# A change to a kernel

A Trainium2 kernel in raw Bass. Each change is traced through the code before it is run; then its result is given, and at the end why.

## The inputs

From the reference program:

~~~python
D_MODEL = 2048
BATCH = 1
SEQ = 256
DEPTH = 1
GLA_HEADS = 4
GLA_DK = 256
GLA_DV = 512
GLA_GATE_RANK = 16
GLA_GATE_TEMP = 16.0
GLA_CHUNK = 64
DSA_HEADS = 16
DSA_HEAD_DIM = 128
IDX_HEADS = 16
IDX_DIM = 64
DSA_TOPK = 256
DSA_QBLOCK = 128
MEM_LEN = 256
XATTN_HEADS = 4
XATTN_HEAD_DIM = D_MODEL // XATTN_HEADS
PEER_HEADS = 8
PEER_NKEYS = 128
PEER_NEXPERTS = PEER_NKEYS * PEER_NKEYS
PEER_KEY_DIM = 256
PEER_HALF = PEER_KEY_DIM // 2
PEER_TOPK = 16
PEER_BLOCK = 64
ROPE_THETA = 10000.0
RMS_EPS = 1e-6
IN_WIDTHS = (
    GLA_HEADS * GLA_DK,
    GLA_HEADS * GLA_DK,
    GLA_HEADS * GLA_DV,
    GLA_HEADS * GLA_DV,
    GLA_GATE_RANK,
    DSA_HEADS * DSA_HEAD_DIM,
    DSA_HEAD_DIM,
    DSA_HEAD_DIM,
    IDX_HEADS * IDX_DIM,
    IDX_DIM,
    IDX_HEADS,
    D_MODEL,
    D_MODEL,
)
IN_DIM = sum(IN_WIDTHS)
kernel_name = "hybrid_gla_dsa_peer_block"
_drawn_inputs = setup_inputs
def setup_inputs(seed: int = 0) -> dict:
    key = jax.random.key(seed)
    ks = jax.random.split(key, 24)
    f32 = jnp.float32
    D = D_MODEL
    L = DEPTH
    def nrm(k, shape, scale):
        return jax.random.normal(k, shape, f32) * scale
    def gain(k, shape):
        return 1.0 + 0.02 * jax.random.normal(k, shape, f32)
    return {
        "x": nrm(ks[0], (BATCH, SEQ, D), 1.0),
        "mem": nrm(ks[1], (BATCH, MEM_LEN, D), 1.0),
        "positions": jnp.broadcast_to(jnp.arange(SEQ, dtype=jnp.int32), (BATCH, SEQ)),
        "norm_mix_g": gain(ks[2], (L, D)),
        "w_in": nrm(ks[3], (L, D, IN_DIM), D ** -0.5),
        "gla_gate_w2": nrm(ks[4], (L, GLA_GATE_RANK, GLA_HEADS * GLA_DK), GLA_GATE_RANK ** -0.5),
        "gla_gate_b": nrm(ks[5], (L, GLA_HEADS * GLA_DK), 0.1),
        "gla_head_norm_g": gain(ks[6], (L, GLA_HEADS, GLA_DV)),
        "w_proj_gla": nrm(ks[7], (L, GLA_HEADS * GLA_DV, D), (GLA_HEADS * GLA_DV) ** -0.5),
        "w_proj_dsa": nrm(ks[8], (L, DSA_HEADS * DSA_HEAD_DIM, D), (DSA_HEADS * DSA_HEAD_DIM) ** -0.5),
        "w_out": nrm(ks[9], (L, D, D), D ** -0.5),
        "norm_x_g": gain(ks[10], (L, D)),
        "norm_mem_g": gain(ks[11], (L, D)),
        "w_xq": nrm(ks[12], (L, D, XATTN_HEADS * XATTN_HEAD_DIM), D ** -0.5),
        "w_xk": nrm(ks[13], (L, D, XATTN_HEADS * XATTN_HEAD_DIM), D ** -0.5),
        "w_xv": nrm(ks[14], (L, D, XATTN_HEADS * XATTN_HEAD_DIM), D ** -0.5),
        "w_xo": nrm(ks[15], (L, XATTN_HEADS * XATTN_HEAD_DIM, D), (XATTN_HEADS * XATTN_HEAD_DIM) ** -0.5),
        "norm_ffn_g": gain(ks[16], (L, D)),
        "peer_wq": nrm(ks[17], (L, D, PEER_HEADS * PEER_KEY_DIM), D ** -0.5),
        "peer_sub_keys": nrm(ks[18], (L, PEER_HEADS, 2, PEER_NKEYS, PEER_HALF), PEER_HALF ** -0.5),
        "peer_u": nrm(ks[19], (L, PEER_NEXPERTS, D), D ** -0.5),
        "peer_v": nrm(ks[20], (L, PEER_NEXPERTS, D), 0.5),
        "norm_final_g": gain(ks[21], (D,)),
    }
def setup_inputs(seed=0):
    import zlib
    import numpy as np
    out = dict(_drawn_inputs(seed))
    spreads = {}
    factors = {'gla_head_norm_g': 2.787,
     'norm_x_g': 4.819,
     'norm_mem_g': 3.886,
     'norm_final_g': 7.622,
     'norm_ffn_g': 5.867}
    for name, (base, spread) in spreads.items():
        noise = np.random.default_rng([zlib.crc32(name.encode()), seed]).standard_normal(out[name].shape)
        drawn = base * np.exp(spread * noise) if base else spread * noise
        out[name] = jnp.asarray(drawn.astype(out[name].dtype))
    for name, factor in factors.items():
        out[name] = (out[name] * factor).astype(out[name].dtype)
    return out
~~~

## The kernel

This version passes the check below. Parts that the changes do not touch are left out, as marked.

~~~python
from contextlib import ExitStack, contextmanager
import numpy as np
import concourse.bass as bass
from concourse import mybir
F32 = mybir.dt.float32
F32R = mybir.dt.float32r
BF16 = mybir.dt.bfloat16
I32 = mybir.dt.int32
U32 = mybir.dt.uint32
ALU = mybir.AluOpType
ACT = mybir.ActivationFunctionType
AX = mybir.AxisListType
P = 128
T = 256
TT = T // P
D = 2048
KT = D // P
# ... lines 18 to 21 left out
GLA_H, DK, DV, RANK = 4, 256, 512, 16
GATE_TEMP = 16.0
DSA_H, DH, IDX_H, IDX_D = 16, 128, 16, 64
TOPK = min(256, T // 4)
XH, XD = 4, D // 4
PEER_H, NKEYS, PTOP = 8, 128, 16
# ... lines 28 to 30 left out
VCOLS = D // 2
LATE = tuple(range(GROUPS - 4, GROUPS))
EARLY = LATE[0]
STEPS = 2 * NKEYS
PER_BATCH = 2 * BATCH
LATE_ROWS = 2 * PTOP * len(LATE)
LATE_ALONE = (1, 6, 11, 16, 21, 26, 31)
LATE_PAIRED = (33, 36, 38, 41, 43, 46, 48, 51, 53, 56, 58)
TILES_GROW = {48: 24}
ROWS_GROW = {len(LATE_ALONE): 8, 18: 16, 19: 16}
# ... lines 41 to 46 stand in the diff
COLS_KEPT = 4
COLS_ASIDE = 4
COLS_RINGED = 6
COLS_BY_VECTOR = 3
COLS = 6
# ... lines 52 to 54 left out
COL = {}
_at = 0
for _name, _w in (("g_q", GLA_H * DK), ("g_k", GLA_H * DK), ("g_v", GLA_H * DV), ("g_r", GLA_H * DV), ("g_low", RANK),
                  ("d_q", DSA_H * DH), ("d_k", DH), ("d_v", DH), ("i_q", IDX_H * IDX_D), ("i_k", IDX_D), ("i_w", IDX_H),
                  ("gate_a", D), ("gate_b", D)):
    COL[_name] = _at
# ... lines 61 to 79 left out
C_END = C_IOTA + NKEYS
# ... lines 81 to 90 left out
def constants():
# ... lines 92 to 94 left out
    for n, m in enumerate(LEVELS):
        c[:, C_MASK + n * P:C_MASK + (n + 1) * P] = (j // (2 * m) == i // (2 * m)) & (j % (2 * m) < m) & (i % (2 * m) >= m)
    for d, inv, sgn in ((DH, INV_D, SGN_D), (IDX_D, INV_I, SGN_I)):
# ... lines 98 to 102 left out
    c[:, C_IOTA:] = np.arange(NKEYS, dtype=np.float32)
# ... lines 104 to 106 left out
        self.eng, self.sem, self.apart, self.base, self.n = eng, sem, apart, 0, 0
# ... lines 108 to 111 left out
        for ins in steps:
# ... lines 113 to 137 left out
def hybrid_block(nc, a):
    ctx = ExitStack()
    sems = {}
    def sem(name):
        if name not in sems:
            sems[name] = ctx.enter_context(nc.semaphore(name))
        return sems[name]
    base = (nc.sbuf_base + 63) // 64 * 64
    K = 1024
    def sb(name, shape, at, dt=F32):
        return nc.alloc_sbuf_tensor_at("b_" + name, [P] + list(shape), dt, offset=base + int(at))[:]
    RAW, HI, LO, ACTV, ATTN, HT, SCR, MRG, WRK, SML = (0, 32 * K, 48 * K, 64 * K, 96 * K, 128 * K, 144 * K, 160 * K,
                                                       176 * K, 192 * K)
    raw = sb("raw", [2 * UQ, UK, CH], RAW)
# ... lines 152 to 157 left out
    hT = sb("hT", [KT, T], HT)
    scr = sb("scr", [KT, T], SCR)
    merged = sb("merged", [KT, T], MRG)
    xN = sb("xN", [TT, D], MRG)
    kcT = sb("kcT", [KT, T], MRG)
    vcN = sb("vcN", [TT, D], WRK)
    memN = sb("memN", [TT, D], SCR)
    memT = sb("memT", [KT, T], WRK)
    SMALLW = 3 * P + IDX_H + RANK
    ROWS = DH + IDX_H + RANK
    small_w = sb("small_w", [KT, SMALLW], ATTN)
    cos_d, sin_d, cos_i, sin_i = (sb(n, [T], WRK + k * K) for k, n in enumerate(("cos_d", "sin_d", "cos_i", "sin_i")))
    kiT = sb("kiT", [T], WRK + 4 * K)
    kdT = sb("kdT", [T], WRK + 5 * K)
    vdN = sb("vdN", [TT, DH], WRK + 6 * K)
# ... lines 173 to 176 left out
    idx_w = sb("idx_w", [TT, IDX_H], WRK + 14.5 * K)
# ... lines 178 to 201 left out
    hN = sb("hN", [TT, D], WRK)
    xnN = sb("xnN", [TT, D], HT)
    skN = sb("skN", [2 * PEER_H, P], MRG)
    skT = sb("skT", [2 * PEER_H, P], MRG + 8 * K)
    qp = sb("qp", [2, 2, T], MRG)
# ... lines 207 to 214 stand in the diff
    late_sum = sb("late_sum", [D], RAW + 64 * K)
    row_hot = sb("row_hot", [ROWS_HELD, UNIT, NKEYS], MRG)
    row_ahead = sb("row_ahead", [MADE_AHEAD, UNIT, NKEYS], SCR, BF16)
    col_ahead = [sb(f"col_ahead{n}", [UNIT, NKEYS], WRK + (8 + 2 * n) * K) for n in range(MADE_AHEAD - 4)]
    col_ring = sb("col_ring", [COLS, UNIT, NKEYS], MRG + 4 * K)
    oct_rows = sb("oct_rows", [ROWS_HELD, UNIT, NKEYS], MRG)
    oct_kept = sb("oct_kept", [COLS_KEPT, UNIT, NKEYS], SCR)
    oct_aside = sb("oct_aside", [COLS_ASIDE, UNIT, NKEYS], HT)
    oct_ring = sb("oct_ring", [COLS_RINGED, UNIT, NKEYS], MRG + 4 * K)
    e_hi = sb("e_hi", [2, BATCH, T], MRG, F32R)
    e_lo = sb("e_lo", [2, BATCH, T], MRG + 4 * K, F32R)
# ... lines 226 to 232 stand in the diff
    gains = sb("gains", [G_ROWS], s1 + K)
    g_low = sb("g_low", [T], s1 + K + 384)
    rstd = sb("rstd", [T], s1 + 2 * K + 384)
    masked = sb("masked", [TT, P], s1 + 3 * K + 384)
    sg = sb("sg", [2, 2, T], s1 + 4 * K + 384)
    low_rows = sb("low_rows", [TT, RANK], s1 + 5 * K + 384)
# ... lines 239 to 243 left out
    chosen = sb("chosen", [2, PTOP, PTOP], R + 2 * K)
# ... lines 245 to 247 left out
    tv = sb("tv", [2, PTOP], s0)
    ti = sb("ti", [2, PTOP], s0 + 128, U32)
    tif = sb("tif", [2, PTOP], s0 + 256)
    cv = sb("cv", [PTOP], s0 + 384)
    ci = sb("ci", [PTOP], s0 + 448, U32)
    cpart = sb("cpart", [2, PTOP], s0 + 512, U32)
    cpartf = sb("cpartf", [2, PTOP], s0 + 640)
# ... lines 255 to 259 left out
    stat = sb("stat", [8], s2 + 128)
# ... lines 261 to 267 left out
    assert SML + 4 * C_MASK + 4 * D <= s1 + 4 * K + 384
# ... lines 269 to 273 left out
    bank = [nc.alloc_psum_tensor(f"bank{n}", [P, 512], F32)[:] for n in range(8)]
# ... lines 275 to 285 left out
    def load_pair(sp, apart, p, sources):
        for c, (w, col) in enumerate(sources):
            rows = w.rearrange("(q k p) n -> q p k n", q=UQ, p=P)
            for q in range(UQ):
                apart(w_split, unit(p, c, q) - 2 * UQ + 1)
                sp.dma_start(raw[:, UQ * c + q], rows[q][:, :, bass.ds(col, CH)]).then_inc(w_landed[UQ * c + q], 16)
    def split_high(act, p, c, quarters=range(UQ)):
        for q in quarters:
            act.wait_ge(w_landed[UQ * c + q], p * 16 + 16)
            wait(act, units_used, unit(p, c, q) - UQ + 1)
            act.activation(w_hi[:, q], raw[:, UQ * c + q], ACT.Copy).then_inc(w_high, 1)
# ... lines 297 to 300 left out
    def multiply(pe, p, c, hi, lo, tokens_out=False, operand=None, behind=None):
        wait(pe, bank_free[c], p)
        for q in range(UQ):
# ... lines 304 to 306 left out
            for n in range(2):
                for k in range(UK):
                    kt = UK * q + k
                    for t, (x, w) in enumerate(((hi, w_hi), (lo, w_hi), (hi, w_lo))):
# ... lines 311 to 319 left out
    def multiply_twin(pe, p, c, both, tokens_out=False):
        wait(pe, bank_free[c], p)
        for q in range(UQ):
            pe.wait_ge(w_split, unit(p, c, q) + 1)
            for n in range(2):
                cols = slice(n * P, (n + 1) * P)
                for k in range(UK):
                    kt = UK * q + k
                    first, last = q == 0 and k == 0, q == UQ - 1 and k == UK - 1
                    if tokens_out:
                        wide = (both[:, 0, kt, cols], w_both[:, :, q, k, :])
                        rest = (both[:, 1, kt, cols], w_hi[:, q, k, :])
                    else:
                        wide = (w_hi[:, q, k, cols], both[:, :, kt, :])
                        rest = (w_lo[:, q, k, cols], both[:, 0, kt, :])
                    pe.matmul(twin[c][n], *wide, start=first, stop=False, skip_group_check=True)
# ... lines 336 to 353 left out
    def squares(act, src):
        for q in range(4):
            k = slice(4 * q, 4 * q + 4)
            act.activation(scr[:, k], src[:, k], ACT.Square).then_inc(sem("squares"), 1)
    def sum_tiles(dve, tag):
        dve.wait_ge(sem("squares"), NORMS[tag] + 4)
        dve.tensor_reduce(rstd, scr.rearrange("p k t -> p t k"), AX.X, ALU.add).then_inc(sem("tile_sums"), 1)
# ... lines 361 to 363 left out
    def norm_root(act, tag):
        act.wait_ge(sem("norm_sums"), nth(NORMS, tag) + 1)
        act.activation(rstd, bank[6][:, 0:T], ACT.Sqrt, scale=1.0 / D, bias=const(EPSC)).then_inc(sem("norm_root"), 1)
    def norm_scale(dve, link, tag, src, row, quarters=range(4)):
        for q in quarters:
            if tag == "x":
                factor = bank[6][:, 0:T]
            else:
                factor = rstd
                if q == 0:
                    dve.wait_ge(sem("norm_root"), nth(NORMS, tag) + 1)
                    link(dve.reciprocal(rstd, rstd))
# ... lines 376 to 381 left out
    def operand_high(act, tag, src, hi):
        for q in range(4):
            if tag in NORMED:
                normed(act, tag, q + 1)
            act.activation(hi[:, 4 * q:4 * q + 4], src[:, 4 * q:4 * q + 4], ACT.Copy).then_inc(sem("operand_high"), 1)
# ... lines 387 to 389 left out
    def operand_low(eng, tag, src, hi, lo, pool=False, quarters=range(4)):
        for q in quarters:
            if (q in LOW_BY_POOL[tag]) == pool:
                eng.wait_ge(sem("operand_high"), nth(OPERANDS, tag, 4) + q + 1)
                s = slice(4 * q, 4 * q + 4)
                eng.tensor_tensor(lo[:, s], src[:, s], hi[:, s].bitcast(F32), ALU.subtract
                                  ).then_inc(sem("operand_low_pool" if pool else "operand_low"), 1)
    def residual_high(act, i):
        act.wait_ge(bank_free[1], XO + i + 1)
        for k in range(4 * i, 4 * i + 4):
            ins = act.activation(att_hi[:, k], hT[:, k], ACT.Copy, scale=gains[:, G_FFN + k:G_FFN + k + 1])
# ... lines 401 to 414 left out
        before = nth(TURNED, tag, 8)
# ... lines 416 to 422 left out
    def copy_in(act, tag, dst, steps=range(8)):
        before = nth(TURNED, tag, 8)
        for j in steps:
            act.wait_ge(sem("turned_in"), before + j + 1)
            act.activation(dst[:, 2 * j:2 * j + 2], bank[2 + j % 4].rearrange("p (k t) -> p k t", k=2),
                           ACT.Copy).then_inc(sem("copied_in"), 1)
# ... lines 429 to 444 left out
    def make_oct_cols(eng, o, done):
        for m in range(UNIT):
            at = P + UNIT * o + m
            ins = eng.tensor_scalar(oct_cols(o)[:, m], consts[:, C_IOTA:], turned[:, 1, at:at + 1], None, ALU.is_equal)
        ins.then_inc(sem(done), 1)
    def places(count, first, grow):
        place, back = [], []
        size = first
        for n in range(count):
            size += n in grow
            place.append(n if n < first else size - 1 if n in grow else place[n - size])
# ... lines 456 to 461 stand in the diff
    def raw_half(n):
        return v_raw[tile_place[n // 2]][:, n % 2 * VCOLS:(n % 2 + 1) * VCOLS]
    def routes_in(g):
        extra = GROUPS - EARLY - 2
# ... lines 466 to 471 left out
    def late_at(n):
        ahead = LATE_ALONE + LATE_PAIRED
        first, rest = ahead[-1] + 2, LATE_ROWS - len(ahead)
# ... lines 475 to 477 left out
        return [m for m in range(len(ahead), LATE_ROWS) if first + span * (m - len(ahead)) // rest == n]
# ... lines 479 to 490 left out
    w_in = a["w_in"][0]
    def square(name):
        return a[name][0]
    block = ctx.enter_context(nc.Block())
    @block.sync
    def _(sp):
        apart = Apart(sp, w_split)
# ... lines 498 to 507 stand in the diff
            with sp.Fori(lo, hi) as i:
                load_pair(sp, apart, first + i, [(w, i * 2 * CH + col + c * CH) for c in range(2)])
        def gated(first, gate, w):
            with sp.Fori(0, 4) as i:
                load_pair(sp, apart, i * 2 + first, [(w_in, i * 2 * CH + COL[gate] + c * CH) for c in range(2)])
                load_pair(sp, apart, i * 2 + first + 1, [(w, i * 2 * CH + c * CH) for c in range(2)])
        stream(DQ, 0, 4, w_in, COL["d_q"])
        gated(GB, "gate_b", square("w_proj_dsa"))
        with sp.Fori(0, GLA_H) as h:
            load_pair(sp, apart, h * 3 + GL, [(w_in, h * DK + COL[n]) for n in ("g_q", "g_k")])
            load_pair(sp, apart, h * 3 + GL + 1, [(w_in, h * DV + COL["g_v"] + c * CH) for c in range(2)])
            load_pair(sp, apart, h * 3 + GL + 2, [(w_in, h * DV + COL["g_r"] + c * CH) for c in range(2)])
# ... lines 520 to 522 left out
        sp.wait_ge(sem("unit_spread"), HALF + 2 * (COLS_KEPT + COLS_ASIDE))
        sp.wait_ge(sem("seeded"), 1)
        v_rows = a["peer_v"][0]
        for j in range(NKEYS):
            if j == 2:
                sp.wait_ge(sem("unit_spread"), UNITS)
            if j in TILES_GROW:
                sp.wait_ge(sem("e_split"), TILES_GROW[j])
            elif j >= 3:
# ... lines 532 to 544 stand in the diff
        apart = Apart(pool, sem("keep_ready"))
        def drop_hidden(out, in_, fill, done):
            pool.affine_select(out=out[:, 0:P], in_=in_[:, 0:P], compare_op=ALU.is_ge, fill=fill, base=0,
                               pattern=[[-1, P]], channel_multiplier=1)
            pool.affine_select(out=out[:, P:3 * P], in_=in_[:, P:3 * P], compare_op=ALU.is_ge, fill=fill, base=P,
                               pattern=[[-1, T]], channel_multiplier=1).then_inc(done, 1)
        operand_low(pool, "x", scr, act_hi, act_lo, pool=True)
        pool.wait_ge(sem("idx_added"), IDX_H)
# ... lines 553 to 600 left out
        for m in range(LATE_ROWS):
# ... lines 602 to 604 left out
            elif m >= 1:
                pool.wait_ge(sem("late_used"), m - row_back[m] + 1)
# ... lines 607 to 611 left out
    def _(act):
        act.dma_start(consts, a["consts"]).then_inc(sem("consts_landed"), 16)
        for dst, src in ((gain_rows[G_MIX:G_X], a["norm_mix_g"][0].rearrange("(k p) -> k p", p=P)),
# ... lines 615 to 620 left out
            act.dma_start(dst, src).then_inc(sem("gains_landed"), 16)
        act.wait_ge(sem("ones_ready"), 1)
        act.activation(stat[:, 4:5], ones[:, 0:1], ACT.Sqrt)
        act.wait_ge(sem("consts_landed"), 16)
        act.activation(eps, const(EPSC), ACT.Copy)
        copy_in(act, "x", hT, range(5))
        act.wait_ge(sem("x_summed"), 1)
        act.activation(stat[:, 0:2], gsum[:, 0:2], ACT.Sqrt, scale=1.0 / D, bias=const(EPSC)).then_inc(sem("x_root"), 1)
        copy_in(act, "x", hT, range(5, 8))
        act.wait_ge(sem("gains_turned"), 1)
        act.activation(gains, bank[7][:, 0:G_ROWS], ACT.Copy).then_inc(sem("gains_ready"), 1)
        split_high(act, 0, 0)
        operand_high(act, "x", scr, act_hi)
        for n, tab in enumerate((sin_d, cos_d, sin_i, cos_i)):
            act.wait_ge(sem("angles"), n + 1)
            act.activation(tab, tab, ACT.Sin).then_inc(sem("tables"), 1)
        def swap_halves(src, w, done):
            for s in range(0, P, w):
                o = s ^ w
                ins = act.activation(swap[s:s + w, 0:src.shape[1]], src[o:o + w], ACT.Copy)
            ins.then_inc(done, 1)
        act.wait_ge(sem("small_done"), 3)
        operand_ready(act, "x")
        swap_halves(bank[2][:, 0:T].unsqueeze(1), IDX_D // 2, sem("small_swapped"))
        act.wait_ge(sem("small_roped"), 1)
        swap_halves(bank[3][:, 0:T].unsqueeze(1), DH // 2, sem("small_swapped"))
        rows = bank[4][:, 0:TT * ROWS].rearrange("p (t d) -> p t d", t=TT)
        act.activation(vdN, rows[:, :, 0:DH], ACT.Copy)
        act.activation(idx_w, rows[:, :, DH:DH + IDX_H], ACT.Copy, scale=IDX_H ** -0.5)
        act.activation(low_rows, rows[:, :, DH + IDX_H:], ACT.Copy).then_inc(sem("small_copied"), 1)
        def index_relu(s):
            for h in range(4 * s, 4 * s + 4):
                act.wait_ge(sem("idx_scored"), h + 1)
                wait(act, sem("idx_added"), h - 1)
                act.activation(relu[:, h % 2], bank[2 + h % 4][:, 0:3 * P], ACT.Relu, scale=IDX_D ** -0.5
                               ).then_inc(sem("idx_relued"), 1)
        def dsa_exp(j, par):
            for hh in range(2):
                n = 2 * par + hh
                act.wait_ge(sem("dsa_max"), j * 2 + hh + 1)
                for t, (lo, hi) in enumerate(((0, 1), (1, 3))):
# ... lines 662 to 664 left out
        def dsa_copy_turned(j, par):
            for hh in range(2):
                n = 2 * par + hh
                act.wait_ge(sem("dsa_turned"), j * 2 + hh + 1)
                act.activation(probs[:, n], bank[2 + n][:, 0:3 * P].rearrange("p (b t) -> p b t", b=3), ACT.Copy
                               ).then_inc(sem("dsa_probsT"), 1)
        def dsa_high(j):
            for hh in range(2):
                act.wait_ge(sem("dsa_out"), j * 2 + hh + 1)
                act.activation(att_hi[:, bass.ds(j * 2 + hh, 1)], bank[6 + hh][:, 0:T].unsqueeze(1), ACT.Copy
# ... lines 675 to 682 left out
        def swap_queries(p, c):
# ... lines 684 to 687 left out
            swap_halves(proj[c], (IDX_D if chunk_in(s, 0, FIRST_DQ - 1) and isinstance(s, int) else DH) // 2, sem("swapped"))
            if isinstance(s, int) and 1 <= s <= FIRST_DQ:
                index_relu(s - 1)
            if isinstance(s, int) and s == 1:
                act.wait_ge(sem("low_turned"), 1)
                act.activation(g_low[0:RANK], bank[7][0:RANK, 0:T], ACT.Copy).then_inc(sem("low_copied"), 1)
# ... lines 694 to 697 left out
        act.dma_start(w2[0:RANK], a["gla_gate_w2"][0]).then_inc(sem("w2_landed"), 16)
# ... lines 699 to 703 left out
        def gate_step(first, gate_evac=sigmoid_gate):
            def step(i):
                evacuating(act, split_high, i * 2 + first, gate_evac)
                evacuating(act, split_high, i * 2 + first + 1, nothing)
# ... lines 708 to 715 left out
        act.activation(ge, ge, ACT.Exp, scale=-1.0).then_inc(sem("gate_exp"), 1)
# ... lines 717 to 721 left out
        def gla_head(h):
            def level_decays(lo, hi):
                for lev in range(lo, hi):
# ... lines 725 to 728 left out
                    act.activation(e[:, :, 1], e[:, :, 1], ACT.Exp, scale=1.0 / GATE_TEMP).then_inc(sem("gla_decay"), 1)
            def evac_qk(p, c):
# ... lines 731 to 733 left out
                act.activation((qg, kg)[c], proj[c], ACT.Copy, scale=(DK ** -0.5, 1.0)[c]).then_inc(bank_free[c], 1)
            def evac_v(p, c):
                multiplied(act, p, c)
                act.activation(vg[:, :, c * CH:(c + 1) * CH], proj[c], ACT.Copy).then_inc(bank_free[c], 1)
# ... lines 738 to 756 left out
            act.activation(rstd, bank[5][:, 0:T], ACT.Sqrt, scale=1.0 / DV, bias=const(EPSC)).then_inc(sem("gla_root"), 1)
            act.wait_ge(sem("gla_gated"), h + 1)
            act.activation(att_hi[:, bass.ds(h * 4, 4)], onorm, ACT.Copy).then_inc(sem("gla_high"), 1)
# ... lines 760 to 823 left out
        for h in range(XH):
            def evac(p, c, h=h):
                multiplied(act, p, c)
                wait(act, sem("cross_scored"), h - 1)
                act.activation(qx[:, h % 2, 2 * c:2 * c + 2], proj[c], ACT.Copy).then_inc(bank_free[c], 1)
# ... lines 829 to 840 left out
        def turned_rows(i):
            for t in range(TT):
# ... lines 843 to 846 left out
                act.activation(hN[:, t, i * 512:(i + 1) * 512], b, ACT.Copy).then_inc(sem("h_rows"), 1)
# ... lines 848 to 860 left out
        def sims_out(j):
# ... lines 862 to 866 left out
            for t in range(TT):
                ins = act.activation(sims[:, t * PEER_H + j], view[:, :, t], ACT.Copy, scale=stat[:, 2 + t:3 + t])
            ins.then_inc(sem("sims_ready"), 1)
        def peer_out(j):
# ... lines 871 to 873 left out
            act.activation(qp[:, c], proj[c], ACT.Copy).then_inc(bank_free[c], 1)
        def peer_high(j, quarters):
            split_high(act, PQ + j // 2, j % 2, quarters)
        def gate_exp(g):
            act.wait_ge(sem("routed"), g + 1)
            act.activation(stat[:, 4:5], cv[:, 0:1], ACT.Copy, scale=-1.0).then_inc(sem("best_negated"), 1)
            act.wait_ge(sem("best_negated"), g + 1)
            act.activation(gates_all[:, g * PTOP:(g + 1) * PTOP], cv, ACT.Exp, bias=stat[:, 4:5],
                           accum_out=gate_sums[:, g:g + 1]).then_inc(sem("gate_exped"), 1)
        def copy_unit(u):
            act.wait_ge(sem("unit_spread"), u + 1)
            t, at = divmod(UNIT * u, P)
            act.activation(spread[:, t, :, at:at + UNIT], bank[u % 2].rearrange("p (i t) -> p i t", t=UNIT), ACT.Copy).then_inc(sem("spread_copied"), 1)
        apart_hot = Chain(act, sem("hot_step"), Apart(act, sem("consts_landed")))
        def distance(out, table, u):
            for k in range(UNIT):
                at = UNIT * u + k
                ins = act.activation(out[:, k], consts[:, C_IOTA:], ACT.Abs, scale=-1.0, bias=turned[:, table, at:at + 1])
            return ins
        def copy_octet(o):
            act.wait_ge(sem("unit_spread"), HALF + 2 * o + 2)
            for h in range(2):
                at = 2 * UNIT * o + UNIT * h
                act.activation(spread[:, 1, :, at:at + UNIT], bank[2 * (o % 2) + h].rearrange("p (i t) -> p i t", t=UNIT), ACT.Copy
                               ).then_inc(sem("spread_copied"), 1)
        def mark_unit(u):
# ... lines 900 to 903 left out
            act.activation(col_at(u), col_at(u), ACT.Relu, scale=-1.0, bias=1.0).then_inc(sem("cols_by_act"), 1)
            apart_hot(act.activation(row_ahead[:, u] if u < MADE_AHEAD else row, row, ACT.Relu, scale=-1.0, bias=1.0))
        def make_unit(u):
# ... lines 907 to 912 left out
            for k in range(UNIT):
                at = UNIT * u + k
                ins = act.activation(row[:, k], src[:, k], ACT.Copy, scale=turned[:, 2, at:at + 1])
# ... lines 916 to 918 left out
        def turn_over(n, tables):
            act.wait_ge(sem("tables_in_bank"), n + 1)
            lo, hi = tables
            act.activation(turned[:, lo:hi, 0:P], bank[0][:, 0:(hi - lo) * P].rearrange("p (n t) -> p n t", n=hi - lo), ACT.Copy
                           ).then_inc(sem("tables_turned"), 1)
            act.wait_ge(sem("tables_turned"), n + 1)
        def turn_over_octets(n, tables):
# ... lines 926 to 928 left out
            for h in range(2):
                part = slice(h * EARLY_PAIRS, (h + 1) * EARLY_PAIRS)
                ins = act.activation(turned[part, lo:hi, P:P + P // 2].rearrange("p n (o m) -> p n o m", m=UNIT),
                                     view[part, :, :, h], ACT.Copy)
# ... lines 933 to 937 left out
        def value_high(n):
            act.wait_ge(*landed(v_landed, tile_place, n // 2))
            if n >= 2:
                act.wait_ge(sem("v_high_used"), n - 1)
                act.wait_ge(sem("v_split"), n - 1)
            act.activation(v_hi[:, n % 2], raw_half(n), ACT.Copy).then_inc(sem("v_high"), 1)
        def weights_high(b):
            if b >= 2:
                act.wait_ge(sem("v_used"), PER_BATCH * (b - 1))
            hi, w = weights_of(b, e_hi)
            act.activation(hi, w, ACT.Copy).then_inc(sem("e_high"), 1)
# ... lines 949 to 952 left out
        act.activation(stat[:, 0:2], stat[:, 0:2], ACT.Sqrt, scale=1.0 / D, bias=const(EPSC)).then_inc(sem("row_root"), 1)
# ... lines 954 to 1000 left out
        for n in range(STEPS):
            value_high(n)
            if n % PER_BATCH == 2 and n // PER_BATCH + 1 < NKEYS // BATCH:
                weights_high(n // PER_BATCH + 1)
            for m in late_at(n - 2):
                if m % (2 * PTOP) == PTOP - 1:
                    act.wait_ge(sem("late_used"), m + 1)
                    act.activation(gelu, dots[:, 0:PTOP], ACT.Gelu_apprx_tanh).then_inc(sem("gelu_ready"), 1)
# ... lines 1009 to 1017 stand in the diff
        for half in range(2):
            pe.wait_ge(sem(f"x_landed{half}"), 16)
            turn_in(pe, "x", xN, range(4 * half, 4 * half + 4))
        pe.wait_ge(sem("gains_landed"), 16 * 7)
        pe.transpose(bank[7][:, 0:G_ROWS], gain_rows[0:G_ROWS], ident[0:G_ROWS, 0:G_ROWS]).then_inc(sem("gains_turned"), 1)
        pe.wait_ge(sem("x_scaled"), 1)
# ... lines 1024 to 1030 stand in the diff
            for k in range(KT):
                normed(pe, "x", k // 4 + 1)
                mm = pe.matmul(out, lhs(k), rhs(k), start=(k == 0), stop=(k == KT - 1))
# ... lines 1034 to 1039 stand in the diff
        mm.then_inc(sem("small_done"), 1)
        operand_ready(pe, "x")
        def index_scores(s):
            if s == 0:
                pe.wait_ge(sem("small_roped"), 2)
                pe.wait_ge(sem("small_copied"), 1)
                for t in range(TT):
                    mm = pe.transpose(bank[7][0:RANK, t * P:(t + 1) * P], low_rows[:, t], ident)
                mm.then_inc(sem("low_turned"), 1)
            pe.wait_ge(sem("roped"), s + 1)
            for h in range(4 * s, 4 * s + 4):
                wait(pe, sem("idx_relued"), h - 3)
                c, n, x = s % 2, h // 2 % 2, slice(IDX_D * (h % 2), IDX_D * (h % 2 + 1))
# ... lines 1053 to 1055 left out
        def dsa_logits(j, par):
            if isinstance(j, int) and j < 2:
                pe.wait_ge(sem("low_copied"), 1)
                pe.wait_ge(sem("idx_relued"), IDX_H)
# ... lines 1060 to 1102 left out
        def gated(first, lo, hi):
            def step(i):
                for c in range(2):
                    multiply(pe, i * 2 + first, c, act_hi, act_lo)
                for c in range(2):
                    project(i * 2 + first + 1, c)
            over(pe, lo, hi, step)
        pe.wait_ge(sem("w2_landed"), 16)
        for n in range(8):
            mm = pe.matmul(bank[2 + n // 2][:, (n % 2) * T:(n % 2 + 1) * T], w2[0:RANK, n * P:(n + 1) * P], g_low[0:RANK],
# ... lines 1113 to 1118 left out
        def gla_head(h):
            def scores(lo, hi):
                for lev in range(lo, hi):
# ... lines 1122 to 1126 left out
                    for blk in range(1 if lev == 0 else 2):
                        s = slice(blk * P, (blk + 1) * P)
# ... lines 1129 to 1174 left out
        def run(first, lo, hi, both, tokens_out=False):
            def step(i):
                for c in range(2):
                    multiply_twin(pe, i + first, c, both, tokens_out)
            over(pe, lo, hi, step)
# ... lines 1180 to 1305 left out
        def values(b, last=False):
            for n in range(4 * BATCH):
# ... lines 1308 to 1311 left out
                for parts, x, done in (((e_hi, e_lo), v_hi[:, v], "v_high_used"), ((e_hi,), v_lo[n % 4], "v_used")):
                    if done == "v_used":
                        pe.wait_ge(sem("v_split"), b * 4 * BATCH + n + 1)
# ... lines 1315 to 1320 left out
                    mm.then_inc(sem(done), 1)
# ... lines 1322 to 1341 left out
        pe.wait_ge(sem("late_used"), LATE_ROWS)
# ... lines 1343 to 1346 left out
    def _(dve):
        link = Chain(dve, sem("vector_step"), Apart(dve, sem("ones_ready")))
# ... lines 1349 to 1383 left out
        def rope(src, n, cos_t, sin_t, out, done, bank_done=None):
            wide = [P, n, T]
# ... lines 1386 to 1389 left out
            dve.tensor_tensor(out, rot[:, 0:n], swap[:, 0:n], ALU.add).then_inc(done, 1)
        dve.wait_ge(sem("small_swapped"), 1)
        rope(bank[2][:, 0:T].unsqueeze(1), 1, cos_i, sin_i, kiT.unsqueeze(1), sem("small_roped"))
        dve.wait_ge(sem("small_swapped"), 2)
        rope(bank[3][:, 0:T].unsqueeze(1), 1, cos_d, sin_d, kdT.unsqueeze(1), sem("small_roped"))
# ... lines 1395 to 1493 left out
        link(dve.scalar_tensor_tensor(out=gz.rearrange(flat), in0=gz.rearrange(flat), scalar=0.0, in1=ge.rearrange(flat),
                                      op0=ALU.min, op1=ALU.subtract))
# ... lines 1496 to 1503 left out
        def gla_head(h):
# ... lines 1505 to 1522 left out
            def levels_added(lo, hi):
                for lev in range(lo, hi):
# ... lines 1525 to 1529 left out
                    m = (mask(lev - 1) if lev < 8 else ident).unsqueeze(1).broadcast_to([P, 2, P])
# ... lines 1531 to 1536 left out
                    ins = dve.tensor_tensor(attn[:, 0:3:2], attn[:, 0:3:2], masked, ALU.add)
# ... lines 1538 to 1555 left out
            link(dve.reciprocal(rstd, rstd))
# ... lines 1557 to 1569 left out
        def merge_a(i):
            def evac(p, c):
# ... lines 1572 to 1574 left out
                dve.tensor_tensor(m, m, sg[:, c], ALU.add).then_inc(bank_free[c], 1)
# ... lines 1576 to 1591 left out
        def halves_added(done, c, out):
            dve.wait_ge(sem("half_copied"), done)
            for n in range(2):
                ins = dve.tensor_tensor(out(n), out(n), twin[c][n][:, 1], ALU.add)
            ins.then_inc(bank_free[c], 1)
        def residual_added(p, c, i):
            multiplied(dve, p, c)
            r = [hT[:, 4 * i + 2 * c + n] for n in range(2)]
            link(*[dve.tensor_tensor(r[n], r[n], twin[c][n][:, 1], ALU.add) for n in range(2)])
            for n in range(2):
                ins = dve.tensor_tensor(r[n], r[n], twin[c][n][:, 0], ALU.add)
# ... lines 1603 to 1627 left out
        def cross_probs(h):
            n = 2 * (h % 2)
            dve.wait_ge(sem("cross_exp"), h + 1)
            link(dve.reciprocal(prec[:, n:n + 2], psums[:, n:n + 2]))
# ... lines 1632 to 1634 left out
        def cross_low(h):
            dve.wait_ge(sem("cross_high"), h + 1)
            for n in range(2):
                o = slice(4 * h + 2 * n, 4 * h + 2 * n + 2)
# ... lines 1639 to 1656 left out
        def norm_rows(t):
            if t == 0:
                dve.wait_ge(sem("ffn_gain_landed"), 16 * TT)
            link(dve.scalar_tensor_tensor(out=xnN[:, t], in0=hN[:, t], scalar=stat[:, 2 + t:3 + t], in1=xnN[:, t], op0=ALU.mult,
                                          op1=ALU.mult))
        def top16(step, *rows):
            step(*[dve.max(v[:, 0:8], src) for v, i, src, rest in rows])
            step(*[dve.max_index(i[:, 0:8], v[:, 0:8], src) for v, i, src, rest in rows],
# ... lines 1665 to 1671 stand in the diff
            def step(*steps):
                link.put(*steps)
                between()
                link.settle()
            at = slice(g * PTOP, (g + 1) * PTOP)
            isel = isel_all[:, :, at] if g < EARLY else isel_late
# ... lines 1678 to 1689 stand in the diff
            dve.scalar_tensor_tensor(out=idx_all[:, at], in0=isel[:, 0], scalar=float(NKEYS), in1=isel[:, 1],
                                     op0=ALU.mult, op1=ALU.add).then_inc(sem("routed"), 1)
        def normalize(lo, hi):
            dve.wait_ge(sem("gate_exped"), hi)
            link(dve.reciprocal(gate_parts[:, lo:hi], gate_sums[:, lo:hi]))
            gates = gates_all[:, lo * PTOP:hi * PTOP].rearrange("p (g k) -> p g k", k=PTOP)
            parts = gate_parts[:, lo:hi].unsqueeze(2).broadcast_to([P, hi - lo, PTOP])
            link(dve.tensor_tensor(gates, gates, parts, ALU.mult))
        def dot_row(g, k):
            dve.wait_ge(*row_landed(g, k))
            u = u_ring[:, row_place_of(g, k)]
            dve.tensor_tensor_reduce(u, u, xnN[:, g // PEER_H], 1.0, 0.0, ALU.mult, ALU.add, dots[:, g * PTOP + k:g * PTOP + k + 1]
# ... lines 1702 to 1719 left out
        def weigh(lo, hi):
            dve.wait_ge(sem("gelu_ready"), 1 if lo == 0 else 2)
            at, twice = slice(lo * PTOP, hi * PTOP), slice(lo * PTOP + EARLY_PAIRS, hi * PTOP + EARLY_PAIRS)
# ... lines 1723 to 1725 left out
        def weigh_late(g):
            dve.wait_ge(sem("gelu_ready"), g - EARLY + 3)
            at = slice(g * PTOP, (g + 1) * PTOP)
            dve.tensor_tensor(w_all[:, at], gelu, gates_all[:, at], ALU.mult).then_inc(sem("weights_ready"), 1)
        def mark_octet_rows(o):
            dve.wait_ge(sem("unit_spread"), HALF + 2 * max(0, o - ROWS_HELD + 1))
            for m in range(UNIT):
                at = P + UNIT * o + m
                ins = dve.tensor_scalar(oct_rows[:, o % ROWS_HELD, m], consts[:, C_IOTA:], turned[:, 0, at:at + 1],
                                        turned[:, 2, at:at + 1], ALU.is_equal, ALU.mult)
            ins.then_inc(sem("rows_by_vector"), 1)
        def value_low(n):
# ... lines 1738 to 1740 left out
            if n >= 4:
                dve.wait_ge(sem("v_used"), n - 3)
            dve.tensor_tensor(v_lo[n % 4], raw_half(n), v_hi[:, n % 2].bitcast(F32), ALU.subtract).then_inc(sem("v_split"), 1)
# ... lines 1744 to 1747 left out
        def late_step(m):
# ... lines 1749 to 1754 left out
            if kind == 0:
                dve.tensor_tensor_reduce(row, row, xnN[:, 1], 1.0, 0.0, ALU.mult, ALU.add, dots[:, k:k + 1]
                                         ).then_inc(sem("late_used"), 1)
                return
            w = w_all[:, g * PTOP + k:g * PTOP + k + 1]
            dve.wait_ge(sem("late_used"), m)
            if m == PTOP:
                dve.wait_ge(sem("e_split"), 8)
                dve.tensor_scalar(late_sum, row, w, None, ALU.mult).then_inc(sem("late_used"), 1)
            else:
                dve.scalar_tensor_tensor(out=late_sum, in0=row, scalar=w, in1=late_sum, op0=ALU.mult, op1=ALU.add
                                         ).then_inc(sem("late_used"), 1)
# ... lines 1767 to 1779 left out
        dve.tensor_reduce(stat[:, 0:2], gsum.rearrange("p (t n) -> p t n", t=TT), AX.X, ALU.add).then_inc(sem("row_summed"), 1)
# ... lines 1781 to 1783 left out
        dve.reciprocal(stat[:, 2:4], stat[:, 0:2]).then_inc(sem("row_scaled"), 1)
# ... lines 1785 to 1794 left out
        done = 0
        for n in range(17, 32):
            peer_low(n)
            if n % 5:
                dot_row(0, done)
                done += 1
        norm_rows(1)
        group(0, done)
# ... lines 1803 to 1814 left out
                normalize(EARLY, GROUPS)
        weights_low(0)
        for n in range(STEPS):
            if n % PER_BATCH == 3 and n // PER_BATCH + 1 < NKEYS // BATCH:
                weights_low(n // PER_BATCH + 1)
# ... lines 1820 to 1825 stand in the diff
                                      gsum[:, 7:8]))
# ... lines 1827 to 1839 stand in the diff
_INS = ['x', 'mem', 'positions', 'norm_mix_g', 'w_in', 'gla_gate_w2', 'gla_gate_b', 'gla_head_norm_g', 'w_proj_gla',
        'w_proj_dsa', 'w_out', 'norm_x_g', 'norm_mem_g', 'w_xq', 'w_xk', 'w_xv', 'w_xo', 'norm_ffn_g', 'peer_wq',
        'peer_sub_keys', 'peer_u', 'peer_v', 'norm_final_g']
def kernel(**inputs):
    import concourse.bacc as bacc
# ... lines 1845 to 1849 left out
    args["out"] = nc.dram_tensor("out_0", (1, T, D), F32, kind="ExternalOutput").ap()
# ... lines 1851 to 1853 left out
~~~

## The check

Each version is built for the chip and then run in the instruction-level simulator with its race detector on. The run must end, and the outputs must be finite and agree with the reference within bounds. A version can fail by a data race, a semaphore race, a deadlock, NaN or inf, wrong values, a read of memory that it has not written, or a refusal by the build. The simulator fills memory that was never written with NaN and refuses most reads of bytes that still belong to an earlier tile.

## Change 1, to the kernel above

~~~diff
--- before.py
+++ after.py
@@ -41,6 +41,8 @@
 UNIT = 4
 UNITS = T // UNIT
 HALF = UNITS // 2
+FEW = PTOP // 2
+CANDS = PTOP + (PTOP - 1) * FEW
 EARLY_PAIRS = (EARLY - PEER_H) * PTOP
 assert 2 * EARLY_PAIRS == P
 OCTETS = HALF // 2
@@ -207,8 +209,9 @@
     sims = sb("sims", [GROUPS, 2, NKEYS], SCR)
     R = MRG + 4 * K
     sc2 = sb("sc2", [2, NKEYS], R + K)
-    cand = sb("cand", [PTOP, PTOP], R + 2 * K)
-    cand2 = sb("cand2", [PTOP, PTOP], R + 3 * K)
+    cand = sb("cand", [CANDS], R + 2 * K)
+    cand2 = sb("cand2", [CANDS], R + 3 * K)
+    in_first = sb("in_first", [PTOP], R + 4 * K - 128)
     u_ring = sb("u_ring", [RING, D], ACTV)
     spread = sb("spread", [TT, NKEYS, P], RAW)
     late_row = [sb(f"late_row{n}", [D], at) for n, at in enumerate((SML + 4 * C_MASK, RAW, RAW + 72 * K, RAW + 8 * K))]
@@ -226,7 +229,8 @@
     v_raw = [sb(f"v_raw{n}", [D], at) for n, at in enumerate((HT, WRK + 8 * K, MRG + 8 * K, RAW + 80 * K))]
     v_hi = sb("v_hi", [2, VCOLS], SCR, F32R)
     v_lo = [sb(f"v_lo{n}", [VCOLS], at, F32R) for n, at in enumerate((SCR + 8 * K, SCR + 12 * K, WRK, WRK + 4 * K))]
-    gfin = sb("gfin", [D], HT)
+    gfin = sb("gfin", [D], RAW + 72 * K)
+    gained = sb("gained", [4, 512], RAW)
     consts = sb("consts", [C_END], SML)
     s1 = SML + 4 * ((C_END + 7) // 8 * 8)
     ones = sb("ones", [T], s1)
@@ -456,6 +460,7 @@
             back.append(size)
         return place, back
     tile_place, tile_back = places(NKEYS, 3, TILES_GROW)
+    FIRST_OUT, LAST_OUT = (0, 1, 4, 5), (2, 3, 6, 7)
     row_place, row_back = places(LATE_ROWS, 1, ROWS_GROW)
     def landed(sems, place, n):
         return sems[place[n]], 16 * place[:n + 1].count(place[n])
@@ -498,10 +503,10 @@
         for half in range(2):
             d = slice(half * D // 2, (half + 1) * D // 2)
             sp.dma_start(xN[:, :, d], a["x"][0, :, d].rearrange("(t p) d -> p t d", p=P)).then_inc(sem(f"x_landed{half}"), 16)
-        for dst, name, w in ((0, "i_k", IDX_D), (IDX_D, "i_k", IDX_D), (P, "d_k", DH), (2 * P, "d_v", DH), (3 * P, "i_w", IDX_H),
-                             (3 * P + IDX_H, "g_low", RANK)):
+        for n, (dst, name, w) in enumerate(((0, "i_k", IDX_D), (IDX_D, "i_k", IDX_D), (P, "d_k", DH), (2 * P, "d_v", DH), (3 * P, "i_w", IDX_H),
+                             (3 * P + IDX_H, "g_low", RANK))):
             sp.dma_start(small_w[:, :, dst:dst + w],
-                         w_in[:, COL[name]:COL[name] + w].rearrange("(k p) n -> p k n", p=P)).then_inc(sem("small_landed"), 16)
+                         w_in[:, COL[name]:COL[name] + w].rearrange("(k p) n -> p k n", p=P)).then_inc(sem("small_keys_landed" if n < 3 else "small_rows_landed"), 16)
         for i in range(2):
             load_pair(sp, apart, IQ + i, [(w_in, COL["i_q"] + (2 * i + c) * CH) for c in range(2)])
         def stream(first, lo, hi, w, col=0):
@@ -532,13 +537,13 @@
                 sp.wait_ge(sem("v_split"), 2 * (j - tile_back[j]) + 2)
             where, count = landed(v_landed, tile_place, j)
             sp.dma_start(v_raw[tile_place[j]], v_rows[j * P:(j + 1) * P]).then_inc(where, 16)
-        sp.wait_ge(sem("v_split"), 2 * NKEYS)
+        sp.wait_ge(sem("late_used"), LATE_ROWS)
         sp.dma_start(gfin, a["norm_final_g"].partition_broadcast(P)).then_inc(sem("final_gain_landed"), 16)
-        for t in range(TT):
-            for n in range(4):
-                sp.wait_ge(sem("out_ready"), 4 * t + n + 1)
-                sp.dma_start(a["out"][0, t * P:(t + 1) * P, n * 512:(n + 1) * 512], hN[:, t, n * 512:(n + 1) * 512]
-                             ).then_inc(sem("out_stored"), 16)
+        for i in range(4):
+            for done, n in (("out_by_act", FIRST_OUT[i]), ("out_by_vector", LAST_OUT[i])):
+                t, c = n // 4, slice(n % 4 * 512, (n % 4 + 1) * 512)
+                sp.wait_ge(sem(done), i + 1)
+                sp.dma_start(a["out"][0, t * P:(t + 1) * P, c], hN[:, t, c]).then_inc(sem("out_stored"), 16)
         sp.wait_ge(sem("out_stored"), 16 * TT * 4)
     @block.gpsimd
     def _(pool):
@@ -1009,9 +1014,16 @@
         for n in (0, 1, 4, 5, 2, 3, 6):
             act.wait_ge(sem("v_used"), 2 * NKEYS - 1 + n % 4 // 2)
             ins = act.activation(hN[:, n // 4, n % 4 * 512:(n % 4 + 1) * 512], bank[n], ACT.Square, accum_out=gsum[:, n:n + 1])
+            if n in FIRST_OUT:
+                ins.then_inc(sem("first_squared"), 1)
         ins.then_inc(sem("out_squares"), 1)
         act.wait_ge(sem("out_summed"), 1)
         act.activation(stat[:, 6:8], stat[:, 6:8], ACT.Sqrt, scale=1.0 / D, bias=eps).then_inc(sem("out_root"), 1)
+        act.wait_ge(sem("out_gained"), 4)
+        act.wait_ge(sem("out_scale"), 1)
+        for i, n in enumerate(FIRST_OUT):
+            act.activation(hN[:, n // 4, n % 4 * 512:(n % 4 + 1) * 512], gained[:, i], ACT.Copy, scale=stat[:, n // 4:n // 4 + 1]
+                           ).then_inc(sem("out_by_act"), 1)
     @block.tensor
     def _(pe):
         pe.wait_ge(sem("consts_landed"), 16)
@@ -1024,7 +1036,7 @@
         for t in range(TT):
             mm = pe.matmul(bank[6][:, t * P:(t + 1) * P], ones[:, 0:P], masked[:, t], start=True, stop=True)
         mm.then_inc(sem("x_spread"), 1)
-        pe.wait_ge(sem("small_landed"), 16 * 6)
+        pe.wait_ge(sem("small_keys_landed"), 16 * 3)
         pe.wait_ge(sem("copied_in"), 8)
         pe.wait_ge(sem("gains_ready"), 1)
         def small(out, lhs, rhs):
@@ -1034,6 +1046,7 @@
             return mm
         small(bank[2][:, 0:T], lambda k: small_w[:, k, 0:P], lambda k: scr[:, k]).then_inc(sem("small_done"), 1)
         small(bank[3][:, 0:T], lambda k: small_w[:, k, P:2 * P], lambda k: scr[:, k]).then_inc(sem("small_done"), 1)
+        pe.wait_ge(sem("small_rows_landed"), 16 * 3)
         for t in range(TT):
             mm = small(bank[4][:, t * ROWS:(t + 1) * ROWS], lambda k: scr[:, k, t * P:(t + 1) * P],
                        lambda k: small_w[:, k, 2 * P:])
@@ -1665,7 +1678,7 @@
                  *[dve.match_replace(rest, v[:, 0:8], src, TAKEN) for v, i, src, rest in rows])
             step(*[dve.max(v[:, 8:16], rest) for v, i, src, rest in rows])
             step(*[dve.max_index(i[:, 8:16], v[:, 8:16], rest) for v, i, src, rest in rows])
-        wide = [P, PTOP, PTOP]
+        wide = [P, PTOP - 1, FEW]
         both = [P, 2, PTOP, PTOP]
         iota = consts[:, C_IOTA:C_IOTA + PTOP].unsqueeze(1).unsqueeze(1).broadcast_to(both)
         def route(g, between=lambda: None):
@@ -1678,12 +1691,17 @@
             top16(step, *[(tv[:, s], ti[:, s], sims[:, g, s], sc2[:, s]) for s in range(2)])
             wait(dve, sem("gate_exped"), g)
             step(dve.tensor_copy(tif, ti),
-                 dve.tensor_tensor(cand, tv[:, 0].unsqueeze(2).broadcast_to(wide), tv[:, 1].unsqueeze(1).broadcast_to(wide),
-                                   ALU.add))
-            top16(step, (cv, ci, cand.rearrange("p a b -> p (a b)"), cand2.rearrange("p a b -> p (a b)")))
-            step(dve.tensor_scalar(cpart[:, 0], ci, 4, None, ALU.logical_shift_right),
-                 dve.tensor_scalar(cpart[:, 1], ci, PTOP - 1, None, ALU.bitwise_and))
+                 dve.tensor_scalar(cand[:, 0:PTOP], tv[:, 1], tv[:, 0, 0:1], None, ALU.add),
+                 dve.tensor_tensor(cand[:, PTOP:].rearrange("p (a b) -> p a b", b=FEW),
+                                   tv[:, 0, 1:].unsqueeze(2).broadcast_to(wide),
+                                   tv[:, 1, 0:FEW].unsqueeze(1).broadcast_to(wide), ALU.add))
+            top16(step, (cv, ci, cand, cand2))
+            step(dve.tensor_scalar(cpart[:, 0], ci, 3, None, ALU.logical_shift_right),
+                 dve.tensor_scalar(cpart[:, 1], ci, FEW - 1, None, ALU.bitwise_and))
             step(dve.tensor_copy(cpartf, cpart))
+            step(dve.tensor_scalar(in_first, cpartf[:, 0], 1.0, float(FEW), ALU.is_equal, ALU.mult))
+            step(dve.tensor_tensor(cpartf[:, 1], cpartf[:, 1], in_first, ALU.add),
+                 dve.tensor_scalar(cpartf[:, 0], cpartf[:, 0], -1.0, 0.0, ALU.add, ALU.max))
             step(dve.tensor_tensor(chosen, cpartf.unsqueeze(3).broadcast_to(both), iota, ALU.is_equal))
             step(dve.tensor_tensor(chosen, chosen, tif.unsqueeze(2).broadcast_to(both), ALU.mult))
             step(dve.tensor_reduce(isel, chosen, AX.X, ALU.add))
@@ -1820,6 +1838,11 @@
             value_low(n)
             for m in late_at(n):
                 late_step(m)
+        dve.wait_ge(sem("final_gain_landed"), 16)
+        dve.wait_ge(sem("v_used"), 2 * NKEYS - 1)
+        for i, n in enumerate(FIRST_OUT):
+            dve.wait_ge(sem("first_squared"), i + 1)
+            dve.tensor_tensor(gained[:, i], bank[n], gfin[:, n % 4 * 512:(n % 4 + 1) * 512], ALU.mult).then_inc(sem("out_gained"), 1)
         dve.wait_ge(sem("v_used"), 2 * NKEYS)
         link(dve.tensor_copy(hN[:, 1, 3 * 512:], bank[7]))
         link(dve.tensor_tensor_reduce(hN[:, 1, 3 * 512:], hN[:, 1, 3 * 512:], hN[:, 1, 3 * 512:], 1.0, 0.0, ALU.mult, ALU.add,
@@ -1827,13 +1850,12 @@
         dve.wait_ge(sem("out_squares"), 1)
         dve.tensor_reduce(stat[:, 6:8], gsum.rearrange("p (t n) -> p t n", t=TT), AX.X, ALU.add).then_inc(sem("out_summed"), 1)
         dve.wait_ge(sem("out_root"), 1)
-        link(dve.reciprocal(stat[:, 0:2], stat[:, 6:8]))
-        dve.wait_ge(sem("final_gain_landed"), 16)
-        for t in range(TT):
-            for n in range(4):
-                c = slice(n * 512, (n + 1) * 512)
-                dve.scalar_tensor_tensor(out=hN[:, t, c], in0=bank[4 * t + n], scalar=stat[:, t:t + 1], in1=gfin[:, c],
-                                         op0=ALU.mult, op1=ALU.mult).then_inc(sem("out_ready"), 1)
+        dve.reciprocal(stat[:, 0:2], stat[:, 6:8]).then_inc(sem("out_scale"), 1)
+        dve.wait_ge(sem("out_scale"), 1)
+        for n in LAST_OUT:
+            c = slice(n % 4 * 512, (n % 4 + 1) * 512)
+            dve.scalar_tensor_tensor(out=hN[:, n // 4, c], in0=bank[n], scalar=stat[:, n // 4:n // 4 + 1], in1=gfin[:, c],
+                                     op0=ALU.mult, op1=ALU.mult).then_inc(sem("out_by_vector"), 1)
     ctx.close()
 DSA_PER = 14
 GLA_PER = 8
~~~

### Trace

1. Hunks in order.
 - Adds `FEW = 8` and `CANDS = 16 + 15*8 = 136`.
 - `cand` and `cand2` become 136 floats. `in_first` (16 floats) is new at R+4K-128.
 - `gfin` moves from HT to RAW+72K. `gained` ([4,512], 8 KiB) is new at RAW.
 - `FIRST_OUT` and `LAST_OUT` are new tuples.
 - `small_landed` splits into `small_keys_landed` and `small_rows_landed`.
 - SP waits `late_used` before loading `gfin`; stores alternate on `out_by_act` and `out_by_vector`.
 - ACT gains `first_squared` increments and four scaled copies.
 - PE waits twice for small weights.
 - `route` prunes candidates and decodes indices anew.
 - DVE makes four `gained` products, then `out_scale`, then four outputs.

2. Candidate set: is anything needed lost? `tv` rows come out of `dve.max` in descending order. Pair (a,b) is dominated by (a+1)(b+1)-1 others. For a >= 1 and b >= 8 that is at least 17, so 16 others are at least as large. Row 0 keeps all 16 columns, and rows 1..15 keep 8. Fp32 addition is monotone, so only exact ties could differ. Nothing required is dropped.

3. Decode.
 - ci=0: shift 0, column 0, `in_first` 0, row max(-1,0)=0.
 - ci=9: shift 1, low bits 1, `in_first` = 8, column 9, row 0.
 - ci=16: shift 2, column 0, row 1.
 - ci=75: shift 9, column 3, row 8; directly, (75-16)=59 is row 1+7, column 3.
 - ci=135: shift 16, column 7, row 15.
 All are right. `in_first` is computed in its own `step` from the unmodified `cpartf[:, 0]`. The next step alters columns and rows in disjoint halves, so neither instruction needs the other's result.

4. Shapes. `wide` is [P,15,8]. `tv[:, 0, 1:]` has 15 elements, `tv[:, 1, 0:FEW]` has 8, and `cand[:, PTOP:]` has 120 = 15*8. `tensor_scalar` on `tv[:, 1]` takes `tv[:, 0, 0:1]`, a [P,1] scalar, which the VectorE page allows. `top16` now receives flat 136-wide rows. The two builds of `cand` touch disjoint ranges, and `tv` was settled by the last `step` of `top16`.

5. Do the overlapping bytes hurt? `cand` is R+2048..2592, `cand2` R+3072..3616, `in_first` R+3968..4032. `chosen` ([2,16,16], 2048 bytes) is R+2048..4096 and covers all three. `in_first` is read in the step before `chosen` is first written, and `step` ends with `link.settle()`. The next group's `in_first` write follows the settled `tensor_reduce(isel, chosen...)`. Old `cand2` already filled R+3K..R+4K, so no byte is newly claimed. skT begins at MRG+8K = R+4K, just past it.

6. `between` now runs 16 times per route rather than 14. Could it run past 16 dot rows? The callback is left out. Group 0 enters with `done` = 12 (n in 17..31 with n%5 nonzero), so only 4 rows remained against 14 calls; if it issues dot rows, the callback must already bound itself.

7. Small weights. n=0,1,2 are `i_k`, `i_k`, `d_k`, filling columns 0..255; three DMAs give 48, and PE waits `16 * 3`. Banks 2 and 3 read `0:P` and `P:2*P` only. n=3,4,5 fill 256..415, and PE waits 48 on `small_rows_landed` before `small_w[:, k, 2 * P:]`, 160 wide = ROWS. Each wait needs the full count of its own semaphore, so no partial DMA completion can satisfy it. A hidden waiter on the old name would hang; none is printed.

8. `gfin` at RAW+72K..80K shares bytes with `late_row[2]` and with `spread[1]`, keys 16..31 (64K + 512*16 = 72K). SP waits `late_used >= LATE_ROWS`. DVE increments it once per late row on completion, and PE awaits the same total. So every read of late rows is over, and the gathers that filled them had landed. `ROWS_GROW` opens place 2 at `e_split` 16; late_sum's own wait, `e_split` 8 for keys 0..15, shows two keys per count, so 16 frees keys 0..31. `late_sum` (64K..72K) and `v_raw[3]` (80K on) are adjacent, not shared. That closes the move.

9. `gained` at RAW..RAW+8K shares with `late_row[1]` and `spread[0]`, keys 0..15. Its write follows `dve.wait_ge(sem("final_gain_landed"), 16)`, whose DMA followed all of `late_used`. Place 1 opened at `e_split` 8, after keys 0..15 were consumed. No earlier reader remains.

10. Tail on PSUM. ACT squares banks 0,1,4,5 once `v_used` is 255, incrementing `first_squared` for each; DVE waits i+1 before reading that bank.
 - i=0: bank 0, `first_squared` 1, while ACT may read bank 1.
 - i=2: bank 4, count 3, while ACT may be on bank 5.
 - i=3: bank 5, count 4, while ACT may be on bank 2.
 The PSUM page makes ACT and DVE on one bank × quadrant an error, reads included; here the banks differ each time. ACT queues are FIFO and the increments fire on completion. PE's remaining work after 255 is, by ACT's own `n % 4 // 2`, on banks 2,3,6,7. Those wait for 256 on both engines. DVE then takes bank 7, which ACT never reads.

11. `out_squares` sits on n=6, not in `FIRST_OUT`, so no instruction carries two increments. DVE reduces `gsum`, ACT takes the root, and DVE's `reciprocal` increments `out_scale`. DVE itself waits on it before using `stat[:, 0:2]`, so the pointer scalar is not stale despite the lost `link`. ACT waits `out_gained` 4 and `out_scale` 1. No cycle: the products need only squares, and the squares need only PE.

12. Output writes. ACT rewrites `hN` slices 0,1,4,5, whose squares were complete before `out_gained`. DVE rewrites 2,3,6 after `out_squares`, and 7 after its own linked reduce. The value is bank*gain*1/rms on both paths. `ACT.Copy` with a [P,1] scale is a legal form. SP stores (0,2),(1,3),(4,6),(5,7), each after count i+1 of its engine in that engine's write order; 8 stores meet `16 * TT * 4` = 128.

13. DVE operands: one PSUM input (`bank[n]`) with SBUF `gfin`, which respects the single-PSUM-input limit. Net five extra semaphores; the total in use cannot be formed from what is printed, against 256 in hardware.

14. Weighing: no fault follows from the printed lines. The residual doubts are the left-out `between` body, a hidden wait on an old semaphore name, and the semaphore total. The riskiest new access is the `gfin` DMA over `late_row[2]` and spread bytes, closed by `sp.wait_ge(sem("late_used"), LATE_ROWS)`. The forecast is that the version passes.

Verdict before the run: it passes the check (chance of passing: 87 in 100).

### Result

The version passed the check. It also gave the right result on a Trainium2 chip.

## Why change 1 passed

A near version failed with a data race:

~~~text
PsumBankConflict: PSUM bank conflict (core 0): Activation READ(bank0) and the earlier DVE READ(bank0) both use PSUM bank 0, partitions 0-31, and nothing orders them: the earlier instruction is DVE instruction #2610 and engine Activation is only synchronized with DVE instructions through #2608.
Prior Instruction I-20915 : DVE TensorTensor wait:S[v_used]>=255 out=[dt.float32@b_gained_141_set:[[2048, 128], [1, 512]]] in=[dt.float32@bank0_set:[[512, 128], [1, 512]], dt.float32@b_gfin_140_set:[[2048, 128], [1, 512]]] op=AluOpType.mult  update:S[out_gained]++1
[cut]
~~~

From that version to this one:

~~~diff
--- before.py
+++ after.py
@@ -1015,4 +1015,6 @@
             act.wait_ge(sem("v_used"), 2 * NKEYS - 1 + n % 4 // 2)
             ins = act.activation(hN[:, n // 4, n % 4 * 512:(n % 4 + 1) * 512], bank[n], ACT.Square, accum_out=gsum[:, n:n + 1])
+            if n in FIRST_OUT:
+                ins.then_inc(sem("first_squared"), 1)
         ins.then_inc(sem("out_squares"), 1)
         act.wait_ge(sem("out_summed"), 1)
@@ -1840,4 +1842,5 @@
         dve.wait_ge(sem("v_used"), 2 * NKEYS - 1)
         for i, n in enumerate(FIRST_OUT):
+            dve.wait_ge(sem("first_squared"), i + 1)
             dve.tensor_tensor(gained[:, i], bank[n], gfin[:, n % 4 * 512:(n % 4 + 1) * 512], ALU.mult).then_inc(sem("out_gained"), 1)
         dve.wait_ge(sem("v_used"), 2 * NKEYS)
~~~

The easiest place to break is the new early read of banks 0, 1, 4 and 5. `dve.tensor_tensor(gained[:, i], bank[n], gfin[...])` runs on the Vector engine while the Scalar engine squares the same banks through `act.activation(hN[...], bank[n], ACT.Square, ...)`. Both are released by the same `v_used` count of 255, which orders each of them after the matmuls but not against each other.

The PSUM page states the deciding rule: two engines on one bank × quadrant at once raise `PSUM_COLLISION`, reads against reads included. What keeps it right is the pair `ins.then_inc(sem("first_squared"), 1)` and `dve.wait_ge(sem("first_squared"), i + 1)`. Scalar squares in the order 0, 1, 4, 5, 2, 3, 6, so count i+1 means that bank `FIRST_OUT[i]` has been read, and Scalar never reads it again.

The near version lacks exactly that pair. Its message names both sides: an Activation READ of bank0 and an earlier DVE READ of bank0, the latter being the `TensorTensor` with `wait:S[v_used]>=255`, output `b_gained_141_set` and inputs `bank0_set` and `b_gfin_140_set`. The chip run covers the version with the wait; no chip run of the near version is shown.

The trace in hindsight. The forecast was right. Step 10 decided it, walking `first_squared` against each bank and citing the read-against-read rule. No conclusion is false, but step 11's "the products need only squares" is too narrow: the products also follow `dve.wait_ge(sem("final_gain_landed"), 16)`. That DMA waits on `late_used`, which the Vector engine's earlier late steps complete, so there is still no cycle. Recounted: `CANDS` is 136, ci=135 decodes to row 15 and column 7, the small-weight waits are 48 each, the eight stores give 128, and the switch from 14 to 16 `between` calls per route holds.

Step 8's reading of `e_split` 16 as freeing keys 0..31 was inferred from `late_sum`'s wait, because the writers are left out. Step 6 inferred, without seeing the callback, that it bounds itself. The pass shows that neither leads to a fault in the simulator, and the same holds for the doubts about a hidden waiter on the old semaphore name and the semaphore total.

To carry over. When a second engine is given an earlier read of a PSUM bank that another engine also reads, check for a semaphore from one read to the other; a shared wait on the producing matmul does not keep the two reads apart.
